# A change to a kernel

A Trainium2 kernel in Tile. Each change is traced through the code before it is run; then its result is given, and at the end why.

## The inputs

From the reference program:

~~~python
D_MODEL = 2048
BATCH = 1
SEQ = 256
DEPTH = 2
DEC_BATCH = 8
DEC_SEQ = 8
PAST_LEN = 2048
PAGE_SIZE = 128
N_MIXERS = 2
N_CONV_LAYERS = (DEPTH + 1) // 2
N_ATTN_LAYERS = DEPTH // 2
CONV_WIDTH = 31
CONV_STATE = CONV_WIDTH - 1
WINDOWS = (128, 512, 2048)
DILATIONS = (1, 4, 16)
N_GROUPS = 3
HEAD_DIM = 128
HEADS_PER_GROUP = D_MODEL // (2 * HEAD_DIM)
GROUP_WIDTH = HEADS_PER_GROUP * HEAD_DIM
QKV_WIDTH = N_GROUPS * 3 * GROUP_WIDTH
D_FF = 4 * D_MODEL
RMS_EPS = 1e-6
LN_EPS = 1e-5
NEG_INF = -1e30
SCALE = HEAD_DIM ** -0.5
kernel_name = "conformer_conv_dilated_swa_hybrid_step"
_first_inputs = setup_inputs
_narrow_inputs = setup_inputs
~~~

The reference program's inputs, by name, type and shape:

~~~text
x_prompt: float32 [1, 256, 2048]
x_sample: float32 [8, 8, 2048]
state_conv: float32 [1, 8, 30, 2048]
cache_kv_w128: float32 [1, 8, 128, 2, 8, 128]
cache_kv_w512: float32 [1, 8, 512, 2, 8, 128]
cache_kv_w2048: float32 [1, 8, 2048, 2, 8, 128]
norm_mix: float32 [2, 2048]
norm_mlp: float32 [2, 2048]
norm_final: float32 [2048]
conv_w_pw1: float32 [1, 2048, 4096]
conv_b_pw1: float32 [1, 4096]
conv_w_dw: float32 [1, 31, 2048]
conv_b_dw: float32 [1, 2048]
conv_ln_g: float32 [1, 2048]
conv_ln_b: float32 [1, 2048]
conv_w_pw2: float32 [1, 2048, 2048]
conv_b_pw2: float32 [1, 2048]
attn_w_qkv: float32 [1, 2048, 9216]
attn_w_o: float32 [1, 1024, 2048]
mlp_w1: float32 [2, 2048, 8192]
mlp_w2: float32 [2, 8192, 2048]
~~~

## The kernel

This version passes the check below. Parts that the changes do not touch are left out, as marked.

~~~python
from contextlib import ExitStack
import concourse.bass as bass
import concourse.tile as tile
from concourse import library_config
from concourse import mybir
from concourse._compat import with_exitstack
import concourse._compat as _compat
def _warn_once_fixed(msg, *args, **kwargs):
    kwargs.pop("level", None)
    pass
_compat.warn_once_per_call_stack = _warn_once_fixed
_compat.log.warn_once_per_call_stack = _warn_once_fixed
try:
    import concourse.bass as _b
    _b.log.warn_once_per_call_stack = _warn_once_fixed
except Exception:
    pass
F32 = mybir.dt.float32
F32R = mybir.dt.float32r
BF = mybir.dt.bfloat16
AF = mybir.ActivationFunctionType
OP = mybir.AluOpType
AX = mybir.AxisListType
D = 2048
KB = D // 128
SEQ = 256
NB = 8
NS = 8
T = SEQ + NB * NS
H = 8
G = 3
CW = 31
HALO = CW - 1
SEG = HALO + 8
NSEG = T // 8
RMS_EPS = 1e-6
LN_EPS = 1e-5
NEG = -1e30
SCALE = 128 ** -0.5
WINDOWS = (128, 512, 2048)
DILATIONS = (1, 4, 16)
QKV_ORDER = ((0, 2), (2, 0), (2, 1), (2, 2), (1, 0), (1, 1), (1, 2), (0, 0), (0, 1))
NKEY = 768
NPE = 640
NNEW = 192
HA = 7
PE_FIRST = 2
V_MIX = (0, 16)
V_MLP = (32, 48)
V_FIN = 64
V_BPW1 = 80
V_BDW = 112
V_LNG = 128
V_LNB = 144
V_BPW2 = 160
V_N = 176
C_ID = 0
C_I2 = 128
C_SEL = 192
C_MN = 200
C_N = C_MN + NNEW
B_ID = 0
B_MS = 128
B_MP = B_MS + NPE
B_N = B_MP + 1152
CV_TAPS = {14: (11, 12), 15: (11, 12)}
@with_exitstack
def decoder_step(ctx: ExitStack, tc: tile.TileContext, I, O):
    nc = tc.nc
    pe, act, dve, pool, sp = nc.tensor, nc.scalar, nc.vector, nc.gpsimd, nc.sync
    consts = ctx.enter_context(tc.tile_pool(name="consts", bufs=1))
    rings = ctx.enter_context(tc.tile_pool(name="rings", bufs=3))
    small = ctx.enter_context(tc.tile_pool(name="small", bufs=2))
    big = ctx.enter_context(tc.tile_pool(name="big", bufs=1))
    tmps = [tc.tile_pool(name="tmp", bufs=2)]
    tmp = tmps[0].__enter__()
    psum = ctx.enter_context(tc.tile_pool(name="psum", bufs=3, space=bass.MemoryType.PSUM))
    x = consts.tile([128, KB, T], F32, name="x")
    vecs = consts.tile([128, V_N], F32, name="vecs")
    act.dma_start(vecs[:, :V_BPW1], I["vecs"][:, :V_BPW1])
    pool.load_library(library_config.all_libraries[10])
    ones = consts.tile([128, 128], F32, name="ones")
    pool.memset(ones, 1.0)
    cst = consts.tile([128, C_N], F32, name="cst")
# ... lines 85 to 87 left out
    def vec(o):
        return vecs[:, o:o + 1]
    def mm_tile():
        return psum.tile([128, 512], F32, name="mm", bufs=3)
    def s_tile():
        return psum.tile([128, 512], F32, name="s", bufs=3)
    def o_tile():
        return psum.tile([128, 1024], F32, name="o", bufs=1)
    def load(src, units=16):
        raw = rings.tile([128, 2048], F32, name="raw", bufs=4)
        sp.dma_start(raw[:, :units * 128], src)
        return raw
    def split(raw, u0, units):
        n = units * 128
        wh = rings.tile([128, 1024], F32R, name="wh", bufs=4)
        wl = rings.tile([128, 1024], F32R, name="wl", bufs=4)
        r = raw[:, u0 * 128:u0 * 128 + n]
        act.activation(wh[:, :n], r, AF.Copy)
        dve.tensor_sub(wl[:, :n], r, wh[:, :n])
        return wh, wl
    class Chunk:
        def __init__(self, src, units=16):
            self.raw, self.units, self.parts = load(src, units), units, {}
        def part(self, p):
            if p not in self.parts:
                self.parts[p] = split(self.raw, 8 * p, min(8, self.units - 8 * p))
            return self.parts[p]
        def __getitem__(self, u):
            wh, wl = self.part(u // 8)
            c = (u % 8) * 128
            return wh[:, c:c + 128], wl[:, c:c + 128]
    def mm3(ps, w, xh, xl, start, stop):
        wh, wl = w
        pe.matmul(ps, wh, xh, start=start, stop=False)
        pe.matmul(ps, wh, xl, start=False, stop=False)
        pe.matmul(ps, wl, xh, start=False, stop=stop)
    def split_in(hi, lo, src, scale=None):
        if scale is None:
            act.activation(hi, src, AF.Copy)
            dve.tensor_sub(lo, src, hi)
        else:
            act.activation(hi, src, AF.Copy, scale=scale)
            dve.scalar_tensor_tensor(lo, src, scale, hi, op0=OP.mult, op1=OP.subtract)
    tiny = consts.tile([128, 2], F32, name="tiny")
    def rsqrt(out, v, after=None, temps=None):
        if after is not None:
            act.activation(tiny[:, 0:1], after, AF.Sqrt)
        s, y = temps or (tmp.tile([128, T], F32, name="q", bufs=2) for _ in range(2))
        act.activation(s, v, AF.Sqrt)
        if after is not None:
            act.activation(tiny[:, 1:2], s[:, :1], AF.Sigmoid)
        dve.reciprocal(y, s)
        dve.tensor_mul(s, y, y)
        dve.scalar_tensor_tensor(s, s, -0.5, v, op0=OP.mult, op1=OP.mult)
        dve.scalar_tensor_tensor(out, s, 1.5, y, op0=OP.add, op1=OP.mult)
    def tokens(acc, n, eps):
        ps = s_tile()
        rs = small.tile([128, 4, 4], F32, name="rs", bufs=1)
# ... lines 146 to 157 left out
        dg = tmp.tile([128, T], F32, name="q", bufs=2)
# ... lines 159 to 166 left out
    class Norm:
        def __init__(self, gain):
            self.gain = gain
            self.acc = small.tile([128, T], F32, name="acc", bufs=1)
            self.n = 0
        def add(self, kb, sq=None, eng=dve):
            if self.n == 0:
                act.activation(self.acc, x[:, kb], AF.Square)
            else:
                if sq is None:
                    sq = tmp.tile([128, T], F32, name="sq", bufs=2)
                act.activation(sq, x[:, kb], AF.Square)
                eng.tensor_add(self.acc, self.acc, sq)
            self.n += 1
        def split(self, kb, hi, lo):
            split_in(hi[:, kb], lo[:, kb], x[:, kb], vec(self.gain + kb))
        def finish(self, temps=None):
            ps = s_tile()
            pe.matmul(ps[:, :T], ones, self.acc, start=True, stop=True)
            v, *rest = temps or [tmp.tile([128, T], F32, name="sg", bufs=2)]
            dve.tensor_scalar(v, ps[:, :T], 1.0 / D, RMS_EPS, op0=OP.mult, op1=OP.add)
            self.r = small.tile([128, T], F32, name="r", bufs=1)
            rsqrt(self.r, v, temps=rest)
    def weave(a, b):
        i = j = 0
        while i < len(a) or j < len(b):
            if j * len(a) <= i * len(b) and j < len(b) or i == len(a):
                b[j]()
                j += 1
            else:
                a[i]()
                i += 1
    if True:
        xh = big.tile([128, KB, T], F32R, name="bh")
        xl = big.tile([128, KB, T], F32R, name="bl")
        ah = big.tile([128, KB, T], F32R, name="ah")
        al = big.tile([128, KB, T], F32R, name="al")
# ... lines 204 to 222 left out
        with tc.tile_pool(name="conv", bufs=1) as conv:
            w1 = {j: Chunk(I["pw1"][2 + j]) for j in (1, 0)}
            wdw = conv.tile([128, KB * CW], F32, name="wdw")
            sp.dma_start(wdw, I["wdw"])
            sts = {}
            def state(f):
                q = f // 4
                if q not in sts:
                    sts[q] = conv.tile([128, 4, NB * HALO], F32, name="st", bufs=2)
                    sp.dma_start(sts[q], I["st"][:, 4 * q:4 * q + 4])
                return sts[q][:, f % 4].rearrange("p (b r) -> p b r", b=NB)
            state(0)
            r0 = small.tile([128, T], F32, name="r", bufs=1)
            act.activation(r0, pr, AF.Copy)
            for kb in range(KB):
                t = conv.tile([128, T], F32, name="pacc", bufs=4)
# ... lines 239 to 241 left out
            d = big.tile([128, KB, T], F32, name="bh")
            stats = o_tile()
            gates = []
            negm = conv.tile([128, T], F32, name="negm")
            wbuf = big.tile([128, 3, NSEG, SEG], F32, name="bl")
            def glu_steps(f):
                box = {}
                def half(j, k):
                    def go():
                        if f == 0:
                            if k == 0:
                                box[j] = conv.tile([128, T], F32, name="pacc", bufs=4)
                                dve.tensor_mul(box[j], ps0[j], r0)
                            return
                        if f == 1 and k == 0:
                            box["w"] = w1[j]
                            box[j] = mm_tile()[:, :T]
                        elif k == 0:
                            box["w"] = Chunk(I["pw1"][2 * f + j])
                            box[j] = mm_tile()[:, :T]
                        for kt in range(8 * k, 8 * k + 8):
                            mm3(box[j], box["w"][kt], ah[:, kt], al[:, kt], kt == 0, kt == KB - 1)
                    return go
                def gate():
                    box["s"] = sg = tmp.tile([128, T], F32, name="sg", bufs=2)
                    gates.append(sg)
                    act.activation(sg, box[1], AF.Sigmoid, bias=vec(V_BPW1 + KB + f))
                def rest():
                    gl = conv.tile([128, HALO + T], F32, name="gl", bufs=2)
# ... lines 271 to 285 left out
            def dw(f, k):
                return wdw[:, f * CW + k:f * CW + k + 1]
            def seg(a):
                return a.rearrange("p (a b) -> p a b", b=8)
            def tap_steps(fs):
# ... lines 291 to 293 left out
                def win(f, k):
                    return wbuf[:, f % 3, :, k:k + 8]
                def begin():
                    for f in fs:
                        box[f] = s_tile()
                        box["p", f] = pa = conv.tile([128, T], F32, name="pacc", bufs=4)
                        act.activation(seg(pa), win(f, k_pool), AF.Identity, scale=dw(f, k_pool), bias=vec(V_BDW + f))
                        if n_pe:
                            box["pe"] = mm_tile()
                            pe_taps(0, PE_FIRST)
                def pe_taps(a, b):
                    for i in range(a, min(b, n_pe)):
                        f, = fs
                        dg = conv.tile([128, 128], F32, name="dg", bufs=8)
                        act.activation(dg, ident, AF.Copy, scale=dw(f, n_dve + i))
                        pe.matmul(seg(box["pe"][:, :T]), dg, win(f, n_dve + i), start=(i == 0), stop=(i == n_pe - 1))
                def pool_taps(i):
                    n = CW - k_pool - 1
                    for k in range(k_pool + 1 + n * i // n_dve, k_pool + 1 + n * (i + 1) // n_dve):
                        for f in fs:
                            pa = box["p", f]
                            pr_ = conv.tile([128, T], F32, name="prod", bufs=4)
                            act.activation(seg(pr_), win(f, k), AF.Copy, scale=dw(f, k))
                            pool.tensor_add(pa, pa, pr_)
                def tap(k):
                    def go():
                        n = max(0, n_pe - PE_FIRST)
                        pool_taps(k)
                        pe_taps(PE_FIRST + n * k // n_dve, PE_FIRST + n * (k + 1) // n_dve)
                        for f in fs:
                            a = seg(box[f][:, :T])
                            if k:
                                dve.scalar_tensor_tensor(a, win(f, k), dw(f, k), a, op0=OP.mult, op1=OP.add)
                            elif f < 2:
                                dve.tensor_scalar(a, win(f, k), dw(f, k), None, op0=OP.mult)
                            else:
                                dve.scalar_tensor_tensor(a, win(f, k), dw(f, k), seg(negm), op0=OP.mult, op1=OP.add)
                    return go
                def end():
                    for f in fs:
# ... lines 334 to 342 left out
                        sq = tmp.tile([128, T], F32, name="sq", bufs=2)
# ... lines 344 to 353 left out
        e1 = small.tile([128, T], F32, name="acc", bufs=1)
        v = tmp.tile([128, T], F32, name="sg", bufs=2)
        t = tmp.tile([128, T], F32, name="sq", bufs=2)
# ... lines 357 to 360 left out
        rstd = small.tile([128, T], F32, name="r", bufs=1)
        rsqrt(rstd, v, gates[-1][:, :1])
        dve.tensor_mul(e1, e1, rstd)
        tb = big.tile([128, KB, T], F32, name="bl")
        ps4 = [mm_tile()[:, :T] for _ in range(3)] + [s_tile()[:, :T]]
        def pw2a(q):
            if q < 0:
                return
            w = Chunk(I["pw2a"][q])
            for j in range(4):
                kt = 4 * q + j
                for ob in range(4):
                    mm3(ps4[ob], w[4 * j + ob], ah[:, kt], al[:, kt], kt == 0, kt == KB - 1)
        for kb in range(KB):
# ... lines 375 to 377 left out
            sg = tmp.tile([128, T], F32, name=("sg", "q", "sq")[kb % 3], bufs=2)
# ... lines 379 to 384 left out
        bh = big.tile([128, KB, T], F32R, name="bh")
        bl = big.tile([128, KB, T], F32R, name="bl")
        norm = Norm(V_MLP[0])
        def pw2_out(ob, ps):
            dve.scalar_tensor_tensor(x[:, ob], ps, vec(V_BPW2 + ob), x[:, ob], op0=OP.add, op1=OP.add)
            norm.split(ob, bh, bl)
            norm.add(ob)
        pw2a(3)
        for ob in range(4):
            pw2_out(ob, ps4[ob])
        for ob in range(4, KB):
# ... lines 396 to 399 left out
            pw2_out(ob, ps)
    def product(src, hi, lo):
        w = Chunk(src)
        ps = mm_tile()[:, :T]
        for kt in range(KB):
            mm3(ps, w[kt], hi[:, kt], lo[:, kt], kt == 0, kt == KB - 1)
        return ps
    def four(src, ps4, hi, lo, norm):
        for q in range(4):
            w = Chunk(src[q])
            for j in range(4):
                kt = 4 * q + j
                if kt == KB - 1:
                    norm.finish()
                for ob in range(4):
                    mm3(ps4[ob], w[4 * j + ob], hi[:, kt], lo[:, kt], kt == 0, kt == KB - 1)
    def mlp(layer, norm, done):
        hh = big.tile([128, KB, T], F32R, name="ah")
        hl = big.tile([128, KB, T], F32R, name="al")
        for hc in range(4):
            ps4 = []
            for ob in range(KB):
# ... lines 422 to 430 left out
                t = tmp.tile([128, T], F32, name="sg", bufs=2)
                q = tmp.tile([128, T], F32, name="q", bufs=2)
# ... lines 433 to 435 left out
            for ob in range(KB):
                ps = product(I[f"w2_{layer}"][hc, ob], hh, hl)
                dve.tensor_add(x[:, ob], x[:, ob], ps)
                if hc == 3:
                    done(ob)
    nxt = Norm(V_MIX[1])
    def done0(ob):
        nxt.split(ob, bh, bl)
        nxt.add(ob)
    mlp(0, norm, done0)
    norm = nxt
    tmps[0].__exit__(None, None, None)
    tmp = None
    with tc.tile_pool(name="attn", bufs=1) as ap:
        oo = big.tile([128, 2, H, T], F32R, name="ah")
        oh, ol = oo[:, 0], oo[:, 1]
        zz = ap.tile([128, 2 * 1024 + 5 * 128], F32R, name="zz")
        qpad = zz[:, :2048].rearrange("p (g b c) -> p g b c", g=2, b=NB)
        pt = zz[:, 2048:].rearrange("p (t c) -> p t c", t=5)
        dve.tensor_scalar(zz[:, :2048].rearrange("p (a b) -> p a b", b=128),
                          ones[:, None, :].to_broadcast([128, 16, 128]), 0.0, None, op0=OP.mult)
        spread = big.tile([128, 5, 1024], F32, name="al")
        cb = ap.tile([128, B_N], BF, name="cb")
        pool.dma_start(cb, I["cb"])
        idb = cb[:, B_ID:B_ID + 128]
        B = {}
        def diag(g, c):
            z = zz[:, g * 1024 + c:g * 1024 + c + 1]
            return bass.AP(tensor=z.tensor, offset=z.offset, ap=[list(z.ap[0]), [136, 8], [1, 8]])
        class Stream:
            AHEAD = 3
            def __init__(self):
                self.todo, self.later = [], []
            def add(self, pe_, post=None, chunk=None, part=0):
                self.todo.append((pe_, post, chunk, part))
            def run(self):
                halves = []
                for _, _, c, p in self.todo:
                    if c is not None and (c, p) not in halves:
                        halves.append((c, p))
                order = []
                for c, _ in halves:
                    if c not in order:
                        order.append(c)
                nload = nsplit = 0
                def loads(upto):
                    nonlocal nload
                    while nload < min(upto, len(order)):
                        order[nload].load()
                        nload += 1
                for pe_, post, c, p in self.todo:
                    need = halves.index((c, p)) if c is not None else nsplit - 1 - self.AHEAD
                    while nsplit < min(need + 1 + self.AHEAD, len(halves)):
                        k, q = halves[nsplit]
                        loads(order.index(k) + 1)
                        k.part(q)
                        loads(order.index(k) + (5 if q == k.parts_n - 1 else 4))
                        nsplit += 1
                    if pe_ is None:
                        post()
                        continue
                    pe_()
                    last, self.later = self.later, ([post] if post is not None else [])
                    for f in last:
                        f()
                for f in self.later:
                    f()
        class Late:
            def __init__(self, src, units=16):
                self.src, self.units, self.parts, self.raw = src, units, {}, None
                self.parts_n = -(-units // 8)
            def load(self):
                self.raw = load(self.src, self.units)
            def part(self, p):
                if p not in self.parts:
                    self.parts[p] = split(self.raw, 8 * p, min(8, self.units - 8 * p))
                return self.parts[p]
            def __getitem__(self, u):
                wh, wl = self.part(u // 8)
                c = (u % 8) * 128
                return wh[:, c:c + 128], wl[:, c:c + 128]
        def softmax_tail(S, m, rows):
            l = small.tile([128, 1], F32, name="l")
            act.activation(S, S, AF.Exp, bias=m[:rows], accum_out=l[:rows])
            dve.reciprocal(l[:rows], l[:rows])
            dve.tensor_scalar(S, S, l[:rows], None, op0=OP.mult)
        todo = []
        def add(pos, pe_, post=None, chunk=None, part=0):
            todo.append((pos, len(todo), (pe_, post, chunk, part)))
        E2 = {}
        slots = [0]
        def piece(kind, h, b, at):
            n = slots[0]
            slots[0] += 1
            t = spread[:, n % 4]
            def fetch():
                sp.dma_start(t, I[kind + "2"][h, b])
            def mult():
                wide = spread[:, 4]
                pool.partition_broadcast(wide, E2[kind, h, b // 4][32 * (b % 4):32 * (b % 4) + 1, :])
                pool.tensor_mul(t, t, wide)
            def total():
                if b == 0:
                    E2["sum", kind, h] = ap.tile([128, NB * NS], F32, name="t" + kind, bufs=2)
                dve.tensor_reduce(E2["sum", kind, h][:, 8 * b:8 * b + 8], t.rearrange("p (a c) -> p a c", a=8),
                                  axis=AX.X, op=OP.add)
            add(at - 2.9, None, fetch)
            add(at, None, mult)
            add(at + 4, None, total)
        def row(kind, h, half, src):
            r = E2[kind, h, half] = ap.tile([128, 1024], F32, name="R", bufs=2)
            for j in range(4):
                b = 4 * half + j
                sp.dma_start(r[32 * j:32 * j + 1, :], src[8 * b:8 * b + 8, :])
        def scores2(h, t0):
            def go():
                E2["qT", h] = ps = s_tile()
                pe.transpose(ps[:64, :128], B[h, 0, 2][:, SEQ:], ident)
            def post():
                q = ap.tile([64, 128], F32, name="qT")
                act.activation(q, E2["qT", h][:64, :128], AF.Copy)
                for half in range(2):
                    row("k", h, half, q)
            add(t0 + 6, go, post)
            for b in range(NB):
                piece("k", h, b, t0 + 8.2 + 1.75 * b)
        def side(h, t0):
            E = {}
            def step(pos, pe_, post=None, chunk=None, part=0):
                add(t0 + pos, pe_, post, chunk, part)
            def v_t(pos, g):
                def go():
                    if g == 0:
                        E["vn"] = ap.tile([128, 3, 3, 128], F32, name="vn")
                    v = B[h, 2, g]
                    E["vt", g] = ps = s_tile()
                    for kb in range(2):
                        pe.transpose(ps[:, kb * 128:kb * 128 + 128], v[:, kb * 128:kb * 128 + 128], ident)
                    pe.transpose(ps[:64, 256:384], v[:, SEQ:], ident)
                def post():
                    ps, vn = E["vt", g], E["vn"]
                    act.activation(vn[:, g, 0:2], ps[:, :256].rearrange("p (a b) -> p a b", a=2), AF.Copy)
                    act.activation(vn[:64, g, 2], ps[:64, 256:384], AF.Copy)
                step(pos, go, post)
            def q_fill():
                for g in range(2):
                    q = B[h, 0, g][:, SEQ:].rearrange("p (b s) -> p b s", b=NB)
                    act.activation(diag(g, 0), q, AF.Copy)
                    dve.tensor_sub(diag(g, 64), q, diag(g, 0))
            def new_s(pos):
                def go():
                    E["new"] = ps = s_tile()
                    for g in range(G):
                        pe.matmul(ps[:64, g * 64:g * 64 + 64], B[h, 0, g][:, SEQ:], B[h, 1, g][:, SEQ:], start=True,
                                  stop=True)
                def post():
                    E["S"] = S = ap.tile([64, NKEY + NNEW], F32, name="S")
                    E["m"] = small.tile([64, 8], F32, name="m")
                    dve.tensor_add(S[:, NKEY:], E["new"][:64, :NNEW], cst[:64, C_MN:C_MN + NNEW])
                    dve.tensor_reduce(E["m"][:, 0:1], S[:, NKEY:], axis=AX.X, op=OP.max)
                step(pos, go, post)
            def scores2_in(pos):
                def go():
                    E["s2"] = ps = s_tile()
                    pe.transpose(ps[:64, :128], E2["sum", "k", h], ident)
                def post():
                    act.activation(E["S"][:, NPE:NKEY], E["s2"][:64, :128], AF.Copy)
                    dve.tensor_reduce(E["m"][:, 3:4], E["s2"][:64, :128], axis=AX.X, op=OP.max)
                step(pos, go, post)
            def p_s(pos, i):
                n = 128 * (i + 1)
                off = B_MP + (0 if i == 0 else 384)
                gss = ((0, 1, 2),) if i == 0 else ((0, 1), (2,))
                def go():
                    if i == 1:
                        both = o_tile()
                    for gs in gss:
                        E["ps", i, gs] = ps = s_tile() if i == 0 else both[:, 512 * (gs[0] // 2):512 * (gs[0] // 2) + 512]
                        for a, g in enumerate(gs):
                            pe.matmul(ps[:, a * n:a * n + n], B[h, 0, g][:, i * 128:i * 128 + 128], B[h, 1, g][:, :n],
                                      start=True, stop=True)
                def post():
                    if i == 0:
                        sp_ = ap.tile([128, 1536], F32, name="Sp")
                        E["Sp"], E["ptp"] = sp_[:, :768], sp_[:, 768:].rearrange("p (a b) -> p a b", b=128)
                    S = E["Sp"]
                    done = 0
                    for gs in gss:
                        w = len(gs) * n
                        dve.tensor_add(S[:, done:done + w], E["ps", i, gs][:, :w], cb[:, off + done:off + done + w])
                        done += w
                    m = small.tile([128, 1], F32, name="mx")
                    dve.tensor_reduce(m, S[:, :3 * n], axis=AX.X, op=OP.max, negate=True)
                    softmax_tail(S[:, :3 * n], m, 128)
                step(pos, go, post)
            def p_t(pos, i, c0):
                def go():
                    E["pt", i, c0] = ps = s_tile()
                    for c in range(3):
                        pe.transpose(ps[:, c * 128:c * 128 + 128], E["Sp"][:, (c0 + c) * 128:(c0 + c + 1) * 128], ident)
                def post():
                    act.activation(E["ptp"][:, c0:c0 + 3], E["pt", i, c0][:, :384].rearrange("p (a b) -> p a b", a=3), AF.Copy)
                step(pos, go, post)
            def p_o(pos, i):
                n = i + 1
                def go():
                    E["po"] = ps = s_tile()
                    for c in range(3 * n):
                        g, kb = divmod(c, n)
                        pe.matmul(ps[:, :128], E["vn"][:, g, kb], E["ptp"][:, c], start=(c == 0), stop=(c == 3 * n - 1))
                def post():
                    cs = slice(i * 128, i * 128 + 128)
                    split_in(oh[:, h, cs], ol[:, h, cs], E["po"][:, :128])
                step(pos, go, post)
            C0 = {0: (0, 512), 2: (512, 128)}
            def qk(k, *pos):
                c = Late(I["k0"][h], 8) if k == 2 else Late(I["k1"][h, k])
                first, last = k in C0, k in (1, 2)
                c0, n = C0[k if first else 0]
                g = (1, 1, 0)[k]
                nb = 8 if k == 2 else 2
                def half(p):
                    b0 = 0 if k == 2 else (0 if first else 4) + 2 * p
                    done = last and (k == 2 or p == 1)
                    def go():
                        if first and p == 0:
                            E["qk"] = ps = s_tile()
                            pe.matmul(ps[:, :n], idb, cb[:, B_MS + c0:B_MS + c0 + n], start=True, stop=False)
                        ps = E["qk"]
                        wh, wl = c.part(p)
                        for j in range(nb):
                            pe.matmul(ps[:, :n], qpad[:, g, b0 + j], wh[:, j * n:j * n + n], start=False, stop=False)
                            pe.matmul(ps[:, :n], qpad[:, g, b0 + j], wl[:, j * n:j * n + n], start=False,
                                      stop=(done and j == nb - 1))
                        if done:
                            E["out", k] = ps
                    def post():
                        ps, S = E["out", k], E["S"]
                        act.activation(S[:, c0:c0 + n], ps[:64, :n], AF.Copy)
                        dve.tensor_add(S[:, c0:c0 + n], ps[64:128, :n], S[:, c0:c0 + n])
                        dve.tensor_reduce(E["m"][:, k:k + 1], S[:, c0:c0 + n], axis=AX.X, op=OP.max)
                    step(pos[p], go, post if done else None, c, p)
                for p in range(c.parts_n):
                    half(p)
            def s_soft():
                n = small.tile([64, 1], F32, name="mn")
                dve.tensor_reduce(n, E["m"][:, 0:4], axis=AX.X, op=OP.max, negate=True)
                softmax_tail(E["S"], n, 64)
            def s_t(pos, t0, n):
                def go():
                    E["st", t0] = ps = s_tile()
                    for t in range(n):
                        c = (t0 + t) * 128
                        pe.transpose(ps[:, t * 64:t * 64 + 64], E["S"][:, c:c + 128], ident[:64, :64])
                def post():
                    pv = E["st", t0][:, :n * 64].rearrange("p (t c) -> p t c", t=n)
                    act.activation(pt[:, t0:t0 + n, 0:64], pv, AF.Copy)
                    dve.tensor_sub(pt[:, t0:t0 + n, 64:128], pv, pt[:, t0:t0 + n, 0:64])
                step(pos, go, post)
            def n_t(pos):
                def go():
                    E["nt"] = ps = s_tile()
                    for g in range(G):
                        c = NKEY + g * 64
                        pe.transpose(ps[:64, g * 64:g * 64 + 64], E["S"][:, c:c + 64], ident[:64, :64])
                def post():
                    E["pn"] = pn = ap.tile([64, NNEW], F32, name="pn")
                    act.activation(pn, E["nt"][:64, :NNEW], AF.Copy)
                step(pos, go, post)
            def pv(pos, t):
                if t % 2 == 0:
                    E["v", t // 2] = Late(I["v"][h, t // 2]) if t < 4 else Late(I["v0"][h], 8)
                c = E["v", t // 2]
                def go():
                    if t == 0:
                        E["o"] = o_tile()
                    for wi, w in enumerate(c.part(t % 2)):
                        for a in range(2):
                            pe.matmul(E["o"][:, a * 512:a * 512 + 512], pt[:, t], w[:, a * 512:a * 512 + 512],
                                      start=(t == 0 and wi == 0), stop=(t == 4 and wi == 1))
                step(pos, go, None, c, t % 2)
            def s_red():
                om = ap.tile([128, NB, 128], F32, name="Sp")
                E["orr"] = ap.tile([128, 128], F32, name="orr")
                dve.tensor_tensor(om, E["o"].rearrange("p (b d) -> p b d", b=NB),
                                  sel[:, :, None].to_broadcast([128, NB, 128]), op=OP.mult)
                dve.tensor_reduce(E["orr"], om.rearrange("p b d -> p d b"), axis=AX.X, op=OP.add)
            def s_out(pos):
                def go():
                    E["so"] = ps = s_tile()
                    pe.matmul(ps[:, :64], E["orr"], i2, start=True, stop=False)
                    for g in range(G):
                        pe.matmul(ps[:, :64], E["vn"][:64, g, 2], E["pn"][:, g * 64:g * 64 + 64], start=False,
                                  stop=(g == G - 1))
                def post():
                    E["os"] = ap.tile([128, 64], F32, name="os")
                    dve.tensor_copy(E["os"], E["so"][:, :64])
                    if last:
                        s_end()
                step(pos, go, post)
            def s_end():
                dve.tensor_add(E["os"], E["os"], E2["sum", "v", h])
                split_in(oh[:, h, SEQ:], ol[:, h, SEQ:], E["os"])
            last = h == H - 1
            for g in range(G):
                v_t(.3 * g, g)
            step(.9, None, q_fill)
            new_s(1)
            scores2_in(1.3)
            p_s(1.6, 0)
            qk(0, 2.5, 3.5)
            qk(1, 4.6, 5.6)
            p_t(5, 0, 0)
            qk(2, 6.6)
            p_o(7.2, 0)
            p_s(8.2, 1)
            step(8.8, None, s_soft)
            p_t(12.3, 1, 0)
            p_t(12.6, 1, 3)
            s_t(13, 0, 5)
            n_t(13.3)
            p_o(15.5, 1)
            t2 = 12.2 if last else 22.4
            step(t2 - 3, None, lambda: row("v", h, 0, E["S"][:, NPE:NKEY]))
            step(t2 - 3 if last else t2 - .5, None, lambda: row("v", h, 1, E["S"][:, NPE:NKEY]))
            for b in range(NB):
                piece("v", h, b, t0 + t2 + (2 if last else 1.75) * b)
            for t in range(5):
                pv(17 + 2.2 * t, t)
            step(28, None, s_red)
            s_out(31.5)
            if not last:
                step(38.8, None, s_end)
        def qkv_steps(h):
            L = []
            for j in range(9):
                c = Late(I["qkv"][h, j])
                box = {}
                def quarter(q, c=c, j=j, box=box):
                    def go():
                        if q == 0:
                            box["ps"] = mm_tile()[:, :T]
                        for kt in range(4 * q, 4 * q + 4):
                            mm3(box["ps"], c[kt], bh[:, kt], bl[:, kt], kt == 0, kt == KB - 1)
                    def post():
                        r, g = QKV_ORDER[j]
                        ps = box["ps"]
                        if h == 0 and j == 0:
                            w3 = ap.tile([128, 3, T], F32, name="Sp")
                            norm.finish([w3[:, i] for i in range(3)])
                        t = ap.tile([128, T], F32, name=f"{'qkv'[r]}{g}", bufs=2 if j == 0 else 1)
                        if r == 0:
                            dve.scalar_tensor_tensor(t, ps, SCALE, norm.r, op0=OP.mult, op1=OP.mult)
                        else:
                            dve.tensor_mul(t, ps, norm.r)
                            sp.dma_start(O["kv"][h, r - 1, g], t)
                        B[h, r, g] = t
                    L.append((go, post if q == 3 else None, c, q // 2))
                for q in range(4):
                    quarter(q)
            return L
        def wo_steps():
            L = []
            for j in range(8):
                c = Late(I["woa"][j], 2 * HA)
                for a in range(2):
                    for q in range(2):
                        def go(j=j, a=a, c=c, q=q):
                            if q == 0:
                                B["wo", j, a] = mm_tile()[:, :T]
                            for k in range(4 * q, min(4 * q + 4, HA)):
                                mm3(B["wo", j, a], c[a * HA + k], oh[:, k], ol[:, k], k == 0, k == HA - 1)
                        def post(j=j, a=a):
                            ob = 2 * j + a
                            dve.tensor_add(x[:, ob], x[:, ob], B["wo", j, a])
                        L.append((go, post if q else None, c, (a * HA + (6 if q else 3)) // 8))
            return L
        norm2 = Norm(V_MLP[1])
        with tc.manual_schedule():
            for h in range(H + 1):
                for i, st in enumerate(qkv_steps(h) if h < H else wo_steps()):
                    add(36 * h + (i if h < H else 1 if i == 0 else 3.5 + .92 * (i - 1)), *st)
                if h < H:
                    scores2(h, 36 * h)
                if h:
                    side(h - 1, 36 * h)
            S = Stream()
            for _, _, st in sorted(todo, key=lambda e: e[:2]):
                S.add(*st)
            S.run()
        w = Chunk(I["wob"])
        for ob in range(KB):
            ps = mm_tile()[:, :T]
            mm3(ps, w[ob], oh[:, HA], ol[:, HA], True, True)
            dve.tensor_add(x[:, ob], x[:, ob], ps)
            norm2.split(ob, bh, bl)
            norm2.add(ob, ap.tile([128, T], F32, name=f"k{ob % 3}"), pool)
        norm = norm2
    nxt = Norm(V_FIN)
    tmp = ctx.enter_context(tc.tile_pool(name="tmp2", bufs=2))
    fin = []
    def done1(ob):
        if ob == 0:
            fin.append(big.tile([128, KB, T], F32, name="bh"))
        xg = fin[0]
        nxt.add(ob)
        act.activation(xg[:, ob], x[:, ob], AF.Copy, scale=vec(V_FIN + ob))
    mlp(1, norm, done1)
    pr = tokens(nxt.acc, D, RMS_EPS)
    xg = fin[0]
    r1 = small.tile([128, T], F32, name="r", bufs=1)
    act.activation(r1, pr, AF.Copy)
    for q in range(8):
        s2 = slice(2 * q, 2 * q + 2)
        (pool if q in (3, 6) else dve).tensor_tensor(xg[:, s2], xg[:, s2], r1[:, None, :].to_broadcast([128, 2, T]),
                                                     op=OP.mult)
        (act if q % 2 else sp).dma_start(O["y"][:, s2], xg[:, s2])
def _masks():
    import numpy as np
    import ml_dtypes
    cst = np.zeros((128, C_N), np.float32)
    cst[:, C_ID:C_ID + 128] = np.eye(128)
    cst[:, C_I2:C_I2 + 64] = np.concatenate([np.eye(64), np.eye(64)])
    for p in range(128):
        cst[p, C_SEL + p % 64 // 8] = 1.0
    mn = np.full((64, G, 64), NEG, np.float32)
    ms = np.full((128, NPE), NEG, np.float32)
    ms[64:] = 0
    mp = np.full((2, 128, G, 256), NEG, np.float32)
    for b in range(NB):
        for s in range(NS):
# ... lines 867 to 874 left out
        for g in range(G):
            for k in range(q + 1):
                if (q - k) % DILATIONS[g] == 0 and q - k <= WINDOWS[g]:
                    mp[q // 128, q % 128, g, k] = 0
    cst[:64, C_MN:] = mn.reshape(64, NNEW)
    cb = np.zeros((128, B_N), np.float32)
    cb[:64, B_ID:B_ID + 64] = np.eye(64)
    cb[:, B_MS:B_MS + NPE] = ms
    cb[:, B_MP:B_MP + 384] = mp[0][:, :, :128].reshape(128, 384)
    cb[:, B_MP + 384:] = mp[1].reshape(128, 768)
    return cst, cb.astype(ml_dtypes.bfloat16)
def _layout(i):
    import numpy as np
    c = np.ascontiguousarray
    def cols(v):
        return v.reshape(-1, 128).T
    def tiles(w):
        k, n = w.shape
        return w.reshape(k // 128, 128, n // 128, 128).transpose(2, 1, 0, 3)
    a = {}
    xs = np.concatenate([i["x_prompt"].reshape(SEQ, D), i["x_sample"].reshape(NB * NS, D)])
    a["xT"] = c(xs.reshape(T, KB, 128).transpose(2, 1, 0))
    wdw = i["conv_w_dw"][0].reshape(CW, KB, 128).transpose(2, 1, 0).reshape(128, KB * CW)
    a["vecs"] = c(np.concatenate(
        [cols(i["norm_mix"][0]), cols(i["norm_mix"][1]), cols(i["norm_mlp"][0]), cols(i["norm_mlp"][1]),
         cols(i["norm_final"]), cols(i["conv_b_pw1"][0]), cols(i["conv_b_dw"][0]), cols(i["conv_ln_g"][0]),
         cols(i["conv_ln_b"][0]), cols(i["conv_b_pw2"][0])], axis=1))
    a["wdw"] = c(wdw)
    a["st"] = c(i["state_conv"][0].reshape(NB, HALO, KB, 128).transpose(3, 2, 0, 1).reshape(128, KB, NB * HALO))
# ... lines 904 to 913 left out
        a[f"w2_{n}"] = c(i["mlp_w2"][n].reshape(4, KB, 128, KB, 128).transpose(0, 3, 2, 1, 4).reshape(4, KB, 128, 2048))
    w = i["attn_w_qkv"][0].reshape(KB, 128, G, 3, H, 128)
    a["qkv"] = c(w.transpose(4, 2, 3, 1, 0, 5)[:, [g for _, g in QKV_ORDER], [r for r, _ in QKV_ORDER]]
                 .reshape(H, 9, 128, 2048))
    w = i["attn_w_o"][0].reshape(H, 128, KB, 128)
    a["woa"] = c(w[:HA].reshape(HA, 128, 8, 2, 128).transpose(2, 1, 3, 0, 4).reshape(8, 128, 2 * HA * 128))
    a["wob"] = c(w[HA].reshape(128, 2048))
    k0 = i["cache_kv_w128"][0][:, :, 0]
    a["k0"] = c(k0.transpose(2, 3, 0, 1).reshape(H, 128, 1024))
    k1 = i["cache_kv_w512"][0][:, :, 0].reshape(2, 4, 512, H, 128)
    a["k1"] = c(k1.transpose(3, 0, 4, 1, 2).reshape(H, 2, 128, 2048))
    c2 = i["cache_kv_w2048"][0].reshape(NB, 128, 16, 2, H, 128)[:, :, :NS]
    a["k2"] = c(c2[:, :, :, 0].transpose(3, 0, 1, 2, 4).reshape(H, NB, 128, 1024))
# ... lines 927 to 930 left out
    a["v0"] = c(v0.reshape(H, 128, 1024))
    a["cst"], a["cb"] = _masks()
    return a
_OUT = {"y": (128, KB, T), "cp": (128, KB, HALO), "cs": (128, KB, NB * HALO), "kv": (H, 2, G, 128, T)}
def kernel(**inputs):
    import numpy as np
    import concourse.bacc as _bacc
    from concourse.bass_utils import run_bass_kernel_spmd as _run
    arrays = _layout({k: np.asarray(v) for k, v in inputs.items()})
    nc = _bacc.Bacc("TRN2", target_bir_lowering=False, num_devices=1, dynamic_dma_scratch_size=2048)
    I = {k: nc.dram_tensor(k, v.shape, mybir.dt.from_np(v.dtype), kind="ExternalInput").ap() for k, v in arrays.items()}
    O = {k: nc.dram_tensor("out_" + k, s, F32, kind="ExternalOutput").ap() for k, s in _OUT.items()}
    with tile.TileContext(nc) as tc:
        decoder_step(tc, I, O)
    r = _run(nc, [arrays], core_ids=[0]).results[0]
    c = np.ascontiguousarray
    y = r["out_y"].transpose(2, 1, 0).reshape(T, D)
    cp = c(r["out_cp"].transpose(2, 1, 0).reshape(1, 1, HALO, D))
# ... lines 949 to 951 left out
    for g in range(G):
        keep = min(WINDOWS[g], SEQ)
        out.append(c(kv[g, SEQ - keep:SEQ].reshape(1, 1, keep, 2, H, 128)))
        out.append(c(kv[g, SEQ:].reshape(1, NB, NS, 2, H, 128)))
    return tuple(out)
~~~

## The check

Each version is built for the chip and then run in the instruction-level simulator with its race detector on. The run must end, and the outputs must be finite and agree with the reference within bounds. A version can fail by a data race, a semaphore race, a deadlock, NaN or inf, wrong values, a read of memory that it has not written, or a refusal by the build. The simulator fills memory that was never written with NaN and refuses most reads of bytes that still belong to an earlier tile. Tile gives a tile its slot at its first write; tiles of one tag take their slots in the order in which the code first writes them, while other ready work may be reordered; a deadlock over slots is found when the kernel is built. The race detector takes semaphore waits and drains, with what follows from them, as order. Queue order serves between TensorE's matmuls and transposes, except in the row-tile case below; on another engine it does not order a compute instruction's write after an earlier compute instruction's read, whatever the distance. It also counts as data races, when nothing orders them, two engines on one PSUM bank and 32-partition quadrant, reads included; two matmuls from different row tiles of one tiling mode into one bank and quadrant; and two Pool instructions in which different Q7 cores both read or both write the same 16 partitions, the cores being counted from each operand's start partition. A wait on an engine's compute instruction covers its earlier compute instructions. Most reads of SBUF or PSUM bytes last written under another tensor's name are refused, padding included.

## Change 1, to the kernel above

~~~diff
--- before.py
+++ after.py
@@ -514,11 +514,11 @@
                 wh, wl = self.part(u // 8)
                 c = (u % 8) * 128
                 return wh[:, c:c + 128], wl[:, c:c + 128]
-        def softmax_tail(S, m, rows):
+        def softmax_tail(S, src, m, rows):
             l = small.tile([128, 1], F32, name="l")
-            act.activation(S, S, AF.Exp, bias=m[:rows], accum_out=l[:rows])
+            act.activation(S, src, AF.Exp, bias=m[:rows], accum_out=l[:rows])
             dve.reciprocal(l[:rows], l[:rows])
-            dve.tensor_scalar(S, S, l[:rows], None, op0=OP.mult)
+            act.activation(S, S, AF.Copy, scale=l[:rows])
         todo = []
         def add(pos, pe_, post=None, chunk=None, part=0):
             todo.append((pos, len(todo), (pe_, post, chunk, part)))
@@ -541,7 +541,7 @@
                                   axis=AX.X, op=OP.add)
             add(at - 2.9, None, fetch)
             add(at, None, mult)
-            add(at + 4, None, total)
+            add(at + 4.5, None, total)
         def row(kind, h, half, src):
             r = E2[kind, h, half] = ap.tile([128, 1024], F32, name="R", bufs=2)
             for j in range(4):
@@ -554,11 +554,12 @@
             def post():
                 q = ap.tile([64, 128], F32, name="qT")
                 act.activation(q, E2["qT", h][:64, :128], AF.Copy)
-                for half in range(2):
-                    row("k", h, half, q)
+                E2["q", h] = q
+                row("k", h, 0, q)
             add(t0 + 6, go, post)
+            add(t0 + 12, None, lambda: row("k", h, 1, E2["q", h]))
             for b in range(NB):
-                piece("k", h, b, t0 + 8.2 + 1.75 * b)
+                piece("k", h, b, t0 + 9 + 2.2 * b)
         def side(h, t0):
             E = {}
             def step(pos, pe_, post=None, chunk=None, part=0):
@@ -607,26 +608,20 @@
                 off = B_MP + (0 if i == 0 else 384)
                 gss = ((0, 1, 2),) if i == 0 else ((0, 1), (2,))
                 def go():
-                    if i == 1:
-                        both = o_tile()
+                    E["ps", i] = both = o_tile() if i else s_tile()
                     for gs in gss:
-                        E["ps", i, gs] = ps = s_tile() if i == 0 else both[:, 512 * (gs[0] // 2):512 * (gs[0] // 2) + 512]
-                        for a, g in enumerate(gs):
-                            pe.matmul(ps[:, a * n:a * n + n], B[h, 0, g][:, i * 128:i * 128 + 128], B[h, 1, g][:, :n],
-                                      start=True, stop=True)
+                        c, w = gs[0] * n, len(gs) * n
+                        pe.matmul(both[:, c:c + w], idb, cb[:, off + c:off + c + w], start=True, stop=False)
+                        for g in gs:
+                            pe.matmul(both[:, g * n:g * n + n], B[h, 0, g][:, i * 128:i * 128 + 128],
+                                      B[h, 1, g][:, :n], start=False, stop=(g == gs[-1]))
                 def post():
                     if i == 0:
                         sp_ = ap.tile([128, 1536], F32, name="Sp")
                         E["Sp"], E["ptp"] = sp_[:, :768], sp_[:, 768:].rearrange("p (a b) -> p a b", b=128)
-                    S = E["Sp"]
-                    done = 0
-                    for gs in gss:
-                        w = len(gs) * n
-                        dve.tensor_add(S[:, done:done + w], E["ps", i, gs][:, :w], cb[:, off + done:off + done + w])
-                        done += w
                     m = small.tile([128, 1], F32, name="mx")
-                    dve.tensor_reduce(m, S[:, :3 * n], axis=AX.X, op=OP.max, negate=True)
-                    softmax_tail(S[:, :3 * n], m, 128)
+                    dve.tensor_reduce(m, E["ps", i][:, :3 * n], axis=AX.X, op=OP.max, negate=True)
+                    softmax_tail(E["Sp"][:, :3 * n], E["ps", i][:, :3 * n], m, 128)
                 step(pos, go, post)
             def p_t(pos, i, c0):
                 def go():
@@ -680,7 +675,7 @@
             def s_soft():
                 n = small.tile([64, 1], F32, name="mn")
                 dve.tensor_reduce(n, E["m"][:, 0:4], axis=AX.X, op=OP.max, negate=True)
-                softmax_tail(E["S"], n, 64)
+                softmax_tail(E["S"], E["S"], n, 64)
             def s_t(pos, t0, n):
                 def go():
                     E["st", t0] = ps = s_tile()
@@ -739,33 +734,33 @@
             last = h == H - 1
             for g in range(G):
                 v_t(.3 * g, g)
-            step(.9, None, q_fill)
-            new_s(1)
-            scores2_in(1.3)
-            p_s(1.6, 0)
-            qk(0, 2.5, 3.5)
-            qk(1, 4.6, 5.6)
-            p_t(5, 0, 0)
-            qk(2, 6.6)
-            p_o(7.2, 0)
-            p_s(8.2, 1)
-            step(8.8, None, s_soft)
-            p_t(12.3, 1, 0)
-            p_t(12.6, 1, 3)
-            s_t(13, 0, 5)
-            n_t(13.3)
-            p_o(15.5, 1)
-            t2 = 12.2 if last else 22.4
-            step(t2 - 3, None, lambda: row("v", h, 0, E["S"][:, NPE:NKEY]))
-            step(t2 - 3 if last else t2 - .5, None, lambda: row("v", h, 1, E["S"][:, NPE:NKEY]))
+            step(1.2, None, q_fill)
+            new_s(2.4)
+            scores2_in(2.7)
+            p_s(3, 0)
+            qk(0, 3.2, 4.2)
+            qk(1, 5.2, 6.2)
+            p_t(6.4, 0, 0)
+            qk(2, 7.2)
+            p_o(8.6, 0)
+            p_s(9.2, 1)
+            step(9.8, None, s_soft)
+            p_t(13.6, 1, 0)
+            p_t(13.9, 1, 3)
+            s_t(14.6, 0, 5)
+            n_t(14.9)
+            p_o(17, 1)
+            t2, dt = (13.5, 2.1) if last else (26.6, 2.2)
+            step(11.5 if last else 22, None, lambda: row("v", h, 0, E["S"][:, NPE:NKEY]))
+            step(11.5 if last else 30, None, lambda: row("v", h, 1, E["S"][:, NPE:NKEY]))
             for b in range(NB):
-                piece("v", h, b, t0 + t2 + (2 if last else 1.75) * b)
+                piece("v", h, b, t0 + t2 + dt * b)
             for t in range(5):
-                pv(17 + 2.2 * t, t)
-            step(28, None, s_red)
-            s_out(31.5)
+                pv(18 + 2.2 * t, t)
+            step(28.3, None, s_red)
+            s_out(33.2)
             if not last:
-                step(38.8, None, s_end)
+                step(48.5, None, s_end)
         def qkv_steps(h):
             L = []
             for j in range(9):
@@ -878,7 +873,7 @@
                     mp[q // 128, q % 128, g, k] = 0
     cst[:64, C_MN:] = mn.reshape(64, NNEW)
     cb = np.zeros((128, B_N), np.float32)
-    cb[:64, B_ID:B_ID + 64] = np.eye(64)
+    cb[:, B_ID:B_ID + 128] = np.eye(128)
     cb[:, B_MS:B_MS + NPE] = ms
     cb[:, B_MP:B_MP + 384] = mp[0][:, :, :128].reshape(128, 384)
     cb[:, B_MP + 384:] = mp[1].reshape(128, 768)
~~~

### Trace

1. The hunks, in order.
 - `softmax_tail(S, src, m, rows)`: Exp reads `src`, and the normalisation moves from DVE to ACT with `scale=l[:rows]`.
 - `piece`: `total` moves from `at + 4` to `at + 4.5`.
 - `scores2`: `row("k", h, 1, …)` moves to `t0 + 12`, through `E2["q", h]`; k pieces move to `t0 + 9 + 2.2 * b`.
 - `p_s`: the mask enters PSUM by an `idb` matmul (tags `s` and `o`), and the max and Exp read PSUM.
 - `s_soft`: passes `E["S"]` twice.
 - `side` schedule: all positions change, among them v rows at 22 and 30 (last head: 11.5), v pieces at `t2 + dt * b`, `s_red` 28.3, `s_out` 33.2, `s_end` 48.5.
 - `_masks`: `cb[:, B_ID:B_ID + 128]` becomes the full identity.

2. Softmax operands. `act.activation(S, S, AF.Copy, scale=l[:rows])` takes a [P,1] fp32 scale, which the Trainium skill's ScalarE page allows per partition. `l` is written by `accum_out` and then by the reciprocal on DVE, and Tile tracks both, so the cross-engine waits are generated. Closed.

3. Do the mask matmuls in `p_s` break accumulation? For i = 0, n = 128, one group (0,1,2): c = 0, w = 384, one bank, one `start=True`, then three matmuls with `start=False`. For i = 1, n = 256: gs (0,1) gives c = 0, w = 512, bank 0; gs (2,) gives c = 512, w = 256, bank 1. Each bank has one start that covers every column later added to. The Trainium skill's PSUM page states that a matmul without `first_mm` adds where the bit is set; the mask matmul set it. The bf16 operands of the mask are a pair, `idb` with `cb`. Masked entries are near -1e30, and each row's diagonal is unmasked, so Exp stays finite.

4. Does the full identity damage `qk`? Its opening matmul adds `cb[:, B_MS…]`, and `ms[64:] = 0`, so rows 64 to 127 now receive 0 through the identity. Values are unchanged.

5. The `o` tag has one buffer. `p_s(9.2, 1)` takes it and its post reads it after the next PE step, at about 10. `pv(18, 0)` takes it next, and `s_red` reads at 28.3. No overlap.

6. The `R` tag, two slots, sequence k0 (about 6), k1 (12), v0 (22), v1 (30), relative to a period.
 - k0 reads end at 9 + 6.6 = 15.6, and v0 reuses that slot at 22.
 - k1 reads end at 9 + 15.4 = 24.4, and v1 reuses that slot at 30.
 - v0 reads end at 26.6 + 6.6 = 33.2, and the next k0 comes at 42.
 - v1 reads end at 42, which is 6 in the next period; k1 comes at 12.
 - For the last head both rows come at 11.5, with k rows absent; the earlier reads have ended.

 No slot cycle appears.

7. `spread[:, n % 4]`: each call of `scores2` or `side` makes eight pieces, so the slot is b % 4. A piece spans at - 2.9 to at + 4.5, which is 7.4, against a reuse distance of 8.8 (8.4 for the last head). From k to v: k b=4 totals at 22.3, v b=0 fetches at 23.7. From v to the next k: v b=7 totals at 10.5, k b=3 fetches at 12.7. For the last head, v b=0 fetches at 10.6, after the earlier b=4 total at 3.9. Closed in program order.

8. `scores2_in` at 2.7 reads the k sum of the previous period, finished at 24.4 + 4.5 = 28.9 of that period. `row("k", h, 1, …)` at 12 reads `qT`, whose next tile comes a period later. The row at 30 reads `S`, which the next head's `new_s` replaces after 38.4. Closed.

9. When does `s_end` run relative to the readers of `oh`? It is the only writer of the sample columns: `split_in(oh[:, h, SEQ:], ol[:, h, SEQ:], E["os"])`. `p_o` writes only columns 0 to 255. `side(h - 1, 36 * h)` gives head 6 t0 = 252, so `step(48.5, None, s_end)` stands at 300.5.

10. The output-projection steps are added for h = 8 at `36 * h + (… 1 if i == 0 else 3.5 + .92 * (i - 1))`. Step i = 0 stands at 289 with q = 0 and reads k = 0..3. Step i = 1 stands at 291.5 with q = 1, and `range(4, min(8, 7))` gives k = 4, 5, 6: `mm3(B["wo", j, a], c[…], oh[:, k], ol[:, k], …)`. The operand `oh[:, 6]` is all 320 columns, so it includes columns 256 to 319 of head 6.

11. Which comes first? `sorted(todo, key=lambda e: e[:2])` puts 291.5 before 300.5. Before the change `s_end` stood at 252 + 38.8 = 290.8, just ahead of 291.5. Now even the data is late: head 6's last v piece multiplies at 252 + 42 = 294 and totals at 298.5. The wo positions are not in the diff. Steps i = 1, 3, 5, 7, 9 (291.5, 293.34, 295.18, 297.02, 298.86) all precede 300.5.

12. Could Tile repair this? It orders accesses as traced: the matmul is traced first, so the later write gets a wait on the read, not the reverse. `with tc.manual_schedule()` covers all these steps. Head 5's `s_end`, at 216 + 48.5 = 264.5, is well ahead, so head 6 alone is affected.

13. What do those bytes hold? `oo = big.tile([128, 2, H, T], F32R, name="ah")` has one buffer and takes the slot of `mlp(0)`'s `hh`, also `ah`, 5120 words per partition. No line writes `oo[:, :, 6, SEQ:]` before 300.5, so the bytes were last written under `hh`.

14. Remaining places: the last head's v total ends at 13.5 + 14.7 + 4.5 = 32.7, before `s_out` at 33.2. Head 6's `os` is read at 12.5 of the next period and replaced after 33.2. Both close.

15. Weighing: steps 2 to 8 and 14 leave no fault. Steps 9 to 13 give one that holds on every schedule, since it lies in the traced order: the second wo step reads 64 columns of `oh[:, 6]` and `ol[:, 6]` that still hold the earlier `ah` tile's bytes. The forecast is a refused read of memory not written under this tile, ahead of any wrong value at the outputs.

Verdict before the run: it reads memory that it has not written, or goes out of bounds (chance of passing: 3 in 100).

### Result

The version read memory that it had not written, or went out of bounds.

~~~text
RuntimeError: Attempt to read data for sbuf tensor ah_12622 (id: 1387) accessed memory that's potentially conflicting with
  - ah_4526 (line 417, id: 598)
~~~

## Trying a fix

Steps 9 to 13 found this fault. `ah_12622` is the later `ah` tile, `oo`; `ah_4526`, from line 417, is `hh` in `mlp`. Head 6's `s_end` stands at 300.5, so the wo steps must follow it; shortening the new v-piece spacing instead would undo the change.

~~~diff
--- before.py
+++ after.py
@@ -810,5 +810,5 @@
             for h in range(H + 1):
                 for i, st in enumerate(qkv_steps(h) if h < H else wo_steps()):
-                    add(36 * h + (i if h < H else 1 if i == 0 else 3.5 + .92 * (i - 1)), *st)
+                    add(36 * h + (i if h < H else 13 + .62 * i), *st)
                 if h < H:
                     scores2(h, 36 * h)
~~~

The 32 wo steps now stand at 301 to 320.22, after `s_end` at 300.5 and before `s_out` at 321.2, so every head-6 read follows its write. The new risk is the interleaving with the `pv` steps: unit 7 needs an earlier `wh` half, whose slot a later split awaits. No PE step between those points depends on later ACT work, and consecutive wo steps keep that hold short. A fault hidden by the first remains possible. Chance of passing: 84 in 100.

The patched version passed the check.

The run confirms that placing all wo steps after `s_end` removes the refused read; the patched version was not run on a chip. The patch cures the fault and gives up the overlap of the wo steps with `side(7)` before 301. "so the wo steps must follow it" is too wide: only the steps with q = 1 read head 6, while those with q = 0 stop at k = 3. "would undo the change" is too wide as well: a shorter v-piece spacing would take back one part of it. Nor is the interleaving with the `pv` steps new: the unpatched wo steps ran from 289 to 319.1, with the `pv` steps from 306 to 314.8 among them, so the patch only alters how they interleave. No run tested a hunk alone.

## Why change 1 failed

The deciding rule, that most reads of bytes last written under another tile's name are refused, a matmul's operand here among them, comes from the check's description and the message. The reading instruction is not named; likely it is the k = 6 matmul of the second projection step. Before the change, the order of 290.8 ahead of 291.5 protected that read. By the code, a chip would multiply stale MLP values into `x` (not run).

The trace in hindsight. The forecast was right. Steps 9 to 11 decided it: the position of head 6's `s_end` against five wo steps traced ahead of it. Step 13 named the earlier owner, `hh`, which the message confirms. One remark in step 1 is false, without effect on the verdict: not all positions of `side` change, since `v_t(.3 * g, g)` stays as it was. Step 12 supposed how Tile treats traced order under `manual_schedule`; the refused read agrees with it. The patched version keeps the new positions in `side` and the new `p_s` and passes, which for the check agrees with what steps 2 to 8 and 14 closed.

To carry over. When a schedule moves the last write of a buffer later, compare its absolute position with every consumer in other step lists, here 300.5 against the untouched projection step at 291.5, since a read traced before its write sees the slot's earlier contents.
